# Transformer block: modulated norm, two-branch attention, shared and routed experts

A Trainium2 kernel in raw Bass, and a series of changes to it. Each change is traced through the code, then its result is given.

The kernel runs a whole block: modulated normalisation, a two-branch attention mixer, then a feed-forward stage with a shared expert and 64 routed experts. Sync, Pool, ACT, DVE and PE each run their own program, and only semaphores order them; an instruction's increment fires on its completion. A router on PE and DVE ranks the experts into the columns of `etab`, which the sync engine reads to load weights into a ring of `NRING` = 5 slots that reuse earlier buffers. The blocks of `COLS` then pass through gather, gate-up, activation and down projection, and Pool adds the results by indirect DMA to `a["out"]` or `sum_dram`. `join_sums` folds `sum_dram`, which starts as the shared expert's rows, into `a["out"]`, and `overflow_blocks` handles the blocks beyond `NM`.

## The inputs

The reference program's inputs, by name, type and shape:

~~~text
x: float32 [1, 512, 1024]
c: float32 [1, 1024]
ada_w: float32 [1, 1024, 6144]
ada_b: float32 [1, 6144]
mix_norm_g: float32 [1, 1024]
w_in: float32 [1, 1024, 5128]
b_fgate: float32 [1, 8]
qn_a: float32 [1, 64]
kn_a: float32 [1, 64]
qn_b: float32 [1, 64]
kn_b: float32 [1, 64]
rel_bias: float32 [1, 8, 257]
w_proj_a: float32 [1, 512, 1024]
w_proj_b: float32 [1, 512, 1024]
w_out: float32 [1, 1024, 1024]
ffn_norm_g: float32 [1, 1024]
w_router: float32 [1, 1024, 64]
router_bias: float32 [1, 64]
w_gate_e: float32 [1, 64, 1024, 256]
w_up_e: float32 [1, 64, 1024, 256]
w_down_e: float32 [1, 64, 256, 1024]
w_gate_s: float32 [1, 1024, 256]
w_up_s: float32 [1, 1024, 256]
w_down_s: float32 [1, 256, 1024]
~~~

## The kernel

This version passes the check below. Parts that the changes do not touch are left out, as marked.

~~~python
import contextlib
import numpy as np
import concourse.bass as bass
from concourse import mybir
P = 128
D = 1024
S = 512
DH = 64
HA = 8
NH = 16
NT = S // P
KD = D // P
E = 64
NG = 8
TOPG = 4
TOPK = 8
F = 256
EPS = 1e-6
ROUTED_SCALE = 2.5
REL = 128
NTAB = 2 * REL + 1
EXT = 384
N_ADA = 6 * D
HC = 256
SEG = 512
DA = DH + 2
NRING = 5
NFULL = 30
SECOND = (2, 3, 4, 5, 6)
NMAIN = E + len(SECOND)
NEXT = 44
NBLK = NMAIN + NEXT
OVER_GROUPS, OVER_PAIRS = 5, 4
TAIL = 4
NWIDE, NARROW = 14, 96
def block_order():
    first = [(0,), (1,), (2,), (64,), (30, 31), (3,), (4,), (65, 66), (32, 33), (5,), (6,), (67, 68), (34, 35)]
    full = [(j,) for j in range(7, NFULL - TAIL)]
    half = [(j, j + 1) for j in range(36, E, 2)]
    rest, n = [], 0
    for at, cols in enumerate(full):
        rest.append(cols)
        while n < len(half) and (n + 1) * len(full) <= (at + 1) * len(half):
            rest.append(half[n])
            n += 1
    return first + rest + [(j,) for j in range(NFULL - TAIL, NFULL)]
COLS = block_order()
NM = len(COLS)
LOADS = [c for cols in COLS for c in cols if c < E]
def expert_column(c):
    return c if c < E else SECOND[c - E]
USES = [[LOADS.index(expert_column(c)) for c in cols] for cols in COLS]
LAST = [max(n for n, qs in enumerate(USES) if q in qs) for q in range(E)]
COPIES = [sum(len(cols) for cols in COLS[:n]) for n in range(NM + 1)]
PAIRS = [COPIES[n] - n for n in range(NM + 1)]
def sum_order():
    into, singles = [], 0
    for n, cols in enumerate(COLS):
        if len(cols) == 2:
            into.append((0, 1))
        elif n >= NM - TAIL:
            into.append((0,))
        else:
# ... lines 64 to 66 left out
INTO = sum_order()
def sums_before(a, n):
    return sum(a in into for into in INTO[:n]) + (a == 0 and n > NM - TAIL)
NEG = -1e30
NOTOK = 1024.0
T_HI, T_LO, W_1, W_2, W_3, NCOL = range(6)
SLN = 3
C_ID, C_TEX, C_TIN, C_ONE, C_SLOT = 0, 128, 256, 384, 512
C_TOK2, C_M, C_E, C_LOW, C_SC, C_NEG1 = 640, 648, 692, 693, 757, 765
C_CJ, C_CAP, C_LT, C_BR, C_BC = 893, 893 + NMAIN, 957 + NMAIN, 1021 + NMAIN, 1085 + NMAIN
C_N = 1086 + NMAIN
# ... lines 78 to 107 left out
def build(nc, a):
    f32, i32, bf16 = mybir.dt.float32, mybir.dt.int32, mybir.dt.bfloat16
    ALU, ACT, AX = mybir.AluOpType, mybir.ActivationFunctionType, mybir.AxisListType
    st = contextlib.ExitStack()
    with st:
        def sb(name, shape, dt=f32):
            return st.enter_context(nc.sbuf_tensor(name, shape, dt))
        def sem(name):
            return st.enter_context(nc.semaphore(name))
        h2_dram = nc.dram_tensor("h2_rows", (S, D), f32).ap()
        sum_dram = nc.dram_tensor("second_sum", (S, D), f32).ap()
        ext_dram = nc.dram_tensor("bias_rows", (P, HA, EXT), f32).ap()
        cst = sb("cst", [P, C_N])
        R_XM = sb("R_XM", [P, 8192])
        R_HT = sb("R_HT", [P, 4096])
        R_Z = sb("R_Z", [P, 12288])
        R_G = sb("R_G", [P, 8192])
        R_WT = sb("R_WT", [P, 12800])
        R_S = sb("R_S", [P, 3616])
        R_A = sb("R_A", [P, 1024])
        R_W, R_T = R_WT[:, 0:8192], R_WT[:, 8192:12800]
        X = R_XM[:, 0:4096].rearrange("p (t n) -> p t n", t=NT)
        MOD = R_XM[:, 4096:8192].rearrange("p (r n) -> p r n", r=4)
        HT = R_HT[:, :].rearrange("p (k s) -> p k s", k=KD)
        Z = R_Z[:, :].rearrange("p (r t n) -> p r t n", r=3, t=NT)
        G = R_G[:, :].rearrange("p (r t n) -> p r t n", r=2, t=NT)
        WR = R_W[:, :].rearrange("p (b k n) -> p b k n", b=2, k=KD)
        AD = R_T[:, 0:4096].rearrange("p (b k n) -> p b k n", b=2, k=KD)
        AF = [R_Z[:, 2048 * u:2048 * (u + 1)].rearrange("p (k n) -> p k n", k=KD) for u in range(6)]\
            + [AD[:, 0], AD[:, 1]]
        ROWS = R_A[0:32, 0:P]
        ACC = R_A[:, :].rearrange("p (b n) -> p b n", b=4)
        HROW = R_S[:, 0:2048].rearrange("p (b n) -> p b n", b=2)
        JUNK = R_S[:, 2048:3072]
        SQT = R_S[:, 0:2048].rearrange("p (t n) -> p t n", t=NT)
        GN = R_G[:, 0:1024]
        QKT = R_HT[0:DA, 0:2048].rearrange("p (b r s) -> p b r s", b=2, r=2)
        PTS = R_HT[:, 2048:3328]
        TB = R_A[:, :].rearrange("p (b s) -> p b s", b=2)
        T4 = R_T[:, :].rearrange("p (h s) -> p h s", h=9)
        PB = R_S[:, 0:2560].rearrange("p (b s) -> p b s", b=2)
        QS = R_S[:, 2560:3616].rearrange("p (b r t d) -> p b r t d", b=2, r=2, t=NT)
        YT = R_T[:, 0:4096].rearrange("p (k s) -> p k s", k=KD)
        WPA = R_W[:, 0:4096].rearrange("p (k n) -> p k n", k=4)
        WPB = R_W[:, 4096:8192].rearrange("p (k n) -> p k n", k=4)
        MT = HT
        WO = R_Z[:, 0:8192].rearrange("p (k n) -> p k n", k=KD)
        H2T = YT
        WSGU = R_W[:, 0:4096].rearrange("p (g k n) -> p k g n", g=2, k=KD)
        WSD = R_G[:, 5632:7680].rearrange("p (k n) -> p k n", k=2)
        SROW = R_HT[:, 2048:4096].rearrange("p (b n) -> p b n", b=2)
        SCALED = R_G[:, 4096:5120]
        WRT = R_W[:, 6144:6656].rearrange("p (k n) -> p k n", k=KD)
        SILS = R_S[:, 1024:2048].rearrange("p (t n) -> p t n", t=NT)
        ACTS = R_S[:, 2048:3072].rearrange("p (t n) -> p t n", t=NT)
        RX = R_HT[:, 0:NBLK * 10].bitcast(bf16).rearrange("p (j t c) -> p j t c", j=NBLK, t=NT)
        PM = R_HT[:, 1400:1400 + 4 * NBLK].rearrange("p (j t) -> p j t", j=NBLK)
        def tab(at):
            return R_HT[:, at:at + 256].rearrange("p (t e) -> p t e", t=NT)
        SC, BI, MB, RP, SEL, WT, Q1 = (tab(1856 + 256 * n) for n in range(7))
        M8 = R_A[:, 512:768].rearrange("p (g v) -> p g v", g=32)
        GT = R_HT[:, 3392:3648].rearrange("p (t g u) -> p t g u", t=NT, g=NG)
        GE = R_HT[:, 3648:3904].rearrange("p (t g u) -> p t g u", t=NT, g=NG)
        SCT = R_A[0:E, 0:512]
        Q1T, WTT = R_A[0:E, 0:512], R_A[0:E, 512:1024]
        WX = [R_Z[:, 0:6144], R_Z[:, 6144:12288], R_XM[:, 0:6144], R_WT[:, 0:6144], R_WT[:, 6144:12288]]
        WGU = [w[:, 0:4096].rearrange("p (g k n) -> p k g n", g=2, k=KD) for w in WX]
        WDN = [w[:, 4096:6144].rearrange("p (k n) -> p k n", k=2) for w in WX]
        XG = R_G[:, 0:2048].rearrange("p (b n) -> p b n", b=2)
        XT = R_G[:, 2048:4096].rearrange("p (b k s) -> p b k s", b=2, k=KD)
        SIL = R_G[:, 4096:4608].rearrange("p (b n) -> p b n", b=2)
        AR = R_G[:, 4608:5120].rearrange("p (b n) -> p b n", b=2)
        AT = R_G[:, 5120:5632].rearrange("p (b k s) -> p b k s", b=2, k=2)
        OB = R_G[:, 5632:7680].rearrange("p (b n) -> p b n", b=2)
        AH = R_S[:, 0:512].bitcast(bf16).rearrange("p (b t s) -> p b t s", b=2, t=NT)
# ... lines 183 to 186 left out
        QKG = sb("QKG", [P, 2, 2, DH])
        RQ = sb("RQ", [P, 2, NT, NH])
        bfg = sb("bfg", [P, HA])
        rbias = sb("rbias", [P, E])
        TABS = R_G[:, 1024:1024 + HA * NTAB].rearrange("p (h n) -> p h n", h=HA)
        EXTS = R_G[:, 4096:4096 + HA * EXT].rearrange("p (h n) -> p h n", h=HA)
        WF = sb("WF", [P, KD, HA])
        FZ = sb("FZ", [P, 4, NT, HA])
        CUM = sb("CUM", [P, 2, NT, NH])
# ... lines 196 to 201 left out
        OH = sb("OH", [E, 2, NBLK])
        RK = sb("RK", [E, 3, E])
# ... lines 204 to 211 left out
        PS = st.enter_context(nc.psum_tensor("PS", [P, 8, 512], f32))
# ... lines 213 to 236 left out
        s_pt, s_ptd, s_pta, s_pv, s_y = map(sem, (
            "probs_transposed", "pt_ready_dve", "pt_ready_act", "pv_done", "y_ready"))
        s_yt, s_yted, s_ytea, s_wp, s_u, s_m, s_mt, s_mte, s_wo, s_o, s_x2 = map(sem, (
            "y_transposed", "yt_ready_dve", "yt_ready_act", "w_proj_loaded", "u_done", "m_ready",
            "m_transposed", "mt_ready", "w_out_loaded", "out_done", "x2_ready"))
        s_ss2, s_h2, s_h2t, s_h2te, s_ws, s_rt, s_sct, s_sc = map(sem, (
            "x2_root_ready", "h2_row_ready", "h2_transposed", "h2t_ready", "shared_loaded",
            "router_done", "router_scores_ready", "router_scores_turned"))
        s_hb = [sem(f"h2_written{b}") for b in range(2)]
        s_sgu, s_ssil, s_sact, s_sat, s_sate, s_sdn, s_sx = map(sem, (
            "shared_gu_done", "shared_silu_ready", "shared_act_ready", "shared_at_done",
            "shared_at_ready", "shared_down_done", "shared_added"))
        s_sel, s_pos, s_q1, s_ob, s_oend, s_oh1, s_tr, s_trd, s_xm, s_tabs = map(sem, (
            "selected", "positions_done", "slots_ready", "over_counts_ready", "over_ends_done",
            "over_onehot_ready", "tables_transposed", "tables_ready_t", "ext_tables_done", "tables_ready"))
        s_rxc = sem("token_columns_ready")
        s_w12 = sem("weight_parts_added")
        s_xgi = sem("gather_buffers_set")
        s_wgu = [sem(f"gate_up_loaded{n}") for n in range(NRING)]
        s_wd = [sem(f"down_loaded{n}") for n in range(NRING)]
        s_slc, s_high = sem("slot_columns_copied"), sem("upper_tokens_ready")
        s_gat = [sem(f"gathered{b}") for b in range(2)]
        s_sum = [sem(f"added_to_sum{n}") for n in range(2)]
        s_ah, s_ohd, s_sl, s_xt, s_xtd, s_xta, s_gu, s_silu, s_act, s_at, s_ate, s_dn, s_oe, s_ri = map(sem, (
            "onehot_ready", "slots_done", "slot_rows_ready", "x_transposed", "xt_ready_dve",
            "xt_ready_act", "gu_done", "silu_ready", "act_ready", "act_transposed", "at_ready",
            "down_done", "o_ready", "row_index_ready"))
        s_out = sem("residual_written")
        s_sout = [sem(f"shared_written{b}") for b in range(2)]
        s_etab = sem("main_experts_ready")
        s_idle = sem("idle")
        s_dch, s_ach, s_pch = map(sem, ("dve_chain", "act_chain", "pool_chain"))
        block = st.enter_context(nc.Block())
        def need(eng, s, value):
            if isinstance(value, int) and value <= 0:
                return
            eng.wait_ge(s, value)
        def overflow_blocks(eng, nblk, body):
            with eng.Fori(0, OVER_GROUPS) as g:
                with eng.If(2 * OVER_PAIRS * g + NM < nblk):
                    with eng.Fori(0, OVER_PAIRS) as q:
                        for b in range(2):
# ... lines 279 to 281 left out
        def always(eng, j):
            return contextlib.nullcontext()
        def columns(j):
            return COLS[j] if isinstance(j, int) and j < NM else (j + (NMAIN - NM),)
        def weights(i, j, b):
            if isinstance(j, int) and j < NM:
                return [(q % NRING, q // NRING + 1) for q in USES[j]]
            return [(b, i + (E // NRING + 2 - NM // 2))]
        def rows(j):
            return NARROW if isinstance(j, int) and j < NM and NWIDE <= COLS[j][0] < NFULL else P
        def pairs(j):
            return PAIRS[j] if isinstance(j, int) and j <= NM else PAIRS[NM]
        def copies(j):
            return j + pairs(j)
        def sums(n, j):
            if isinstance(j, int) and j <= NM:
                return 16 * sums_before(n, j)
            return 16 * (j + (sums_before(0, NM) - NM))
        class Chain:
            def __init__(self, eng, s):
                self.eng, self.s, self.base, self.n = eng, s, 0, 0
            def __call__(self, ins):
                self.n += 1
                ins.then_inc(self.s, 1)
                self.eng.wait_ge(self.s, self.base + self.n)
            def enter(self, i, first, per):
                if not isinstance(i, int):
                    self.saved = self.base + self.n
                    self.base, self.n = self.saved + (i - first) * per, 0
                    self.per = per
                else:
                    self.saved = None
            def leave(self, count):
                if self.saved is not None:
                    assert self.n == self.per, self.n
                    self.base, self.n = self.saved + count * self.per, 0
        w_in, ada_w = a["w_in"], a["ada_w"]
        BY_DVE, BY_PE = (0, 2, 3, 5, 6, 7), (1, 4)
        PE_ORDER = (1, 0, 2, 3, 4, 5, 6, 7)
        ADA_COLS = ([HC * u for u in range(8)]
                    + [3 * D + HC * u for u in range(8)]
                    + [2 * D + HC * u for u in range(4)] + [5 * D + HC * u for u in range(4)])
        W_COLS = []
# ... lines 325 to 327 left out
        def settle(eng):
            eng.sem_inc(s_idle, 1)
        def by_line(ap, k):
            return ap.rearrange("p (d k) -> p d k", k=k)
        def bc(ap, shape):
            return ap.to_broadcast(shape)
        @block.sync
        def _(sp):
            for row, src in ((0, a["c"]), (8, a["mix_norm_g"]), (16, a["ada_b"][0:2 * D])):
                src = src.rearrange("o (k p) -> (o k) p", p=P) if row == 0 else src.rearrange("(k p) -> k p", p=P)
                sp.dma_start(ROWS[row:row + src.shape[0], :], src).then_inc(s_rows, 16)
            sp.dma_start(cst[:, 0:P], a["consts"][:, 0:P]).then_inc(s_id, 16)
            def ada_step(u):
                return ada_w[:, ADA_COLS[u]:ADA_COLS[u] + HC].rearrange("(k p) n -> p k n", p=P)
            def load_ada(u):
                sp.wait_ge(s_acc, u - 3)
                sp.dma_start(AD[:, u % 2], ada_step(u)).then_inc(s_ada[u % 2], 16)
            def load_w(c):
                if c >= 2:
                    sp.wait_ge(s_proj, 4 * (c - 1))
                sp.dma_start(WR[:, c % 2], w_in[:, W_COLS[c]:W_COLS[c] + SEG].rearrange(
                    "(k p) n -> p k n", p=P)).then_inc(s_w[c % 2], 16)
            def first_ada(u):
                sp.dma_start(AF[u], ada_step(u)).then_inc(s_af[u], 16)
            for u in range(2):
                first_ada(u)
            for t in range(NT):
                sp.dma_start(X[:, t, :], a["x"][P * t:P * (t + 1), :]).then_inc(s_x[t], 16)
            sp.dma_start(cst[:, P:C_N], a["consts"][:, P:C_N]).then_inc(s_cst, 16)
            for u in range(2, 8):
                first_ada(u)
# ... lines 359 to 364 left out
            for n, at in enumerate((3 * D, 4 * D, 2 * D, 5 * D)):
                sp.dma_start(MOD[:, n, :], a["ada_b"][at:at + D].rearrange("(o d) -> o d", o=1)
                             .to_broadcast([P, D])).then_inc(s_modb, 16)
            sp.dma_start(GN, a["ffn_norm_g"].rearrange("(o d) -> o d", o=1).to_broadcast([P, D])).then_inc(s_gn, 16)
# ... lines 369 to 382 left out
            for c in range(6, 10):
                load_w(c)
            sp.wait_ge(s_proj, 36)
            sp.dma_start(WPA, a["w_proj_a"].rearrange("(k p) n -> p k n", p=P)).then_inc(s_wp, 16)
            sp.wait_ge(s_proj, 40)
            sp.dma_start(WPB, a["w_proj_b"].rearrange("(k p) n -> p k n", p=P)).then_inc(s_wp, 16)
            sp.wait_ge(s_yt, 8)
            sp.dma_start(WO, a["w_out"].rearrange("(k p) n -> p k n", p=P)).then_inc(s_wo, 16)
            sp.wait_ge(s_u, 8)
            sp.dma_start(R_W[:, 6144:6656], a["w_router"].rearrange("(p k) n -> p (k n)", p=P)).then_inc(s_ws, 16)
            sp.dma_start(R_W[:, 0:2048], a["w_gate_s"].rearrange("(p k) n -> p (k n)", p=P)).then_inc(s_ws, 16)
            sp.dma_start(R_W[:, 2048:4096], a["w_up_s"].rearrange("(p k) n -> p (k n)", p=P)).then_inc(s_ws, 16)
            sp.wait_ge(s_m, 8)
            sp.dma_start(R_G[:, 5632:7680], a["w_down_s"].rearrange("(p k) n -> p (k n)", p=P)).then_inc(s_ws, 16)
            for t in range(NT):
                sp.wait_ge(s_h2, t + 1)
                sp.dma_start(h2_dram[P * t:P * (t + 1), :], HROW[:, t % 2]).then_inc(s_hb[t % 2], 16)
                sp.dma_start(a["out"][P * t:P * (t + 1), :], X[:, t, :]).then_inc(s_out, 16)
            def load_gate_up(n, e):
                sp.dma_start(WX[n][:, 0:2048], a["w_gate_e"][bass.ds(e, 1)].rearrange(
                    "o (p k) n -> p (o k n)", p=P)).then_inc(s_wgu[n], 16)
                sp.dma_start(WX[n][:, 2048:4096], a["w_up_e"][bass.ds(e, 1)].rearrange(
                    "o (p k) n -> p (o k n)", p=P)).then_inc(s_wgu[n], 16)
            def load_down(n, e):
                sp.dma_start(WX[n][:, 4096:6144], a["w_down_e"][bass.ds(e, 1)].rearrange(
                    "o (p k) n -> p (o k n)", p=P)).then_inc(s_wd[n], 16)
            def expert(c):
                return sp.value_load(etab[0:1, bass.ds(c, 1)], min_val=0, max_val=E - 1)
            sp.wait_ge(s_o, 8)
            for q in range(2):
                load_gate_up(q, q)
                load_down(q, q)
            sp.wait_ge(s_etab, 1)
            for q in range(2, E):
                n, e = q % NRING, expert(LOADS[q])
# ... lines 418 to 428 left out
                load_down(n, e)
            sp.wait_ge(s_tabs, 1)
            nblk = sp.value_load(nover[0:1, 0:1], min_val=0, max_val=NEXT - 4) + NM
            def load_overflow(i, b):
                j = 2 * i + b
                e = expert(j + (NMAIN - NM))
                sp.wait_ge(s_gu, j - 1)
                load_gate_up(b, e)
                sp.wait_ge(s_dn, 2 * (j - 1))
                load_down(b, e)
            overflow_blocks(sp, nblk, load_overflow)
        @block.gpsimd
        def _(pool):
# ... lines 442 to 480 left out
            pool.tensor_copy(RX[:, :, :, 0:2], bc(cst[:, C_TOK2:C_TOK2 + 8].rearrange(
                "p (t c) -> p t c", t=NT).unsqueeze(1), [P, NBLK, NT, 2])).then_inc(s_rxc, 1)
            pool.wait_ge(s_mt, 8)
            pool.wait_ge(s_ss2, 4)
# ... lines 485 to 497 left out
            def add_rows(n, index, part):
                pool.indirect_dma_start(
                    out=sum_dram if n else a["out"],
                    out_offset=bass.IndirectOffsetOnAxis(ap=index[0:part.shape[0], 0:1], axis=0),
                    in_=part, in_offset=None, compute_op=ALU.add,
                    bounds_check=S - 1, oob_is_err=False).then_inc(s_sum[n], 16)
# ... lines 504 to 516 left out
            def join_sums():
                pool.wait_ge(s_sum[1], sums(1, NM))
                pool.wait_ge(s_sum[0], sums(0, NM - TAIL))
                pool.dma_start(a["out"], sum_dram, accum_op=ALU.add, max_dma_last_dim=4 * D).then_inc(s_sum[0], 16)
            for j in range(4):
# ... lines 522 to 524 left out
            for b in range(2):
                pool.wait_ge(s_sout[b], 32)
            for j in range(NM):
                gather(j + 4, j % 2)
# ... lines 529 to 531 left out
            def move_overflow(i, b):
                gather(2 * i + b + 4, b)
                scatter(i, b)
# ... lines 535 to 539 left out
        def _(act):
# ... lines 541 to 559 left out
            def x_row(t):
                if t >= 2:
                    act.wait_ge(s_xpose, 2 * t - 2)
                act.activation(HROW[:, t % 2], X[:, t, :], ACT.Copy, scale=ssx[:, 8 + t:9 + t]).then_inc(s_hrow, 1)
# ... lines 564 to 577 left out
            def take_qkv(r, half):
                for t in range(NT):
                    act.wait_ge(s_proj, 8 * r + 4 * half + t + 1)
                    act.activation(Z[:, bass.ds(r, 1), t, SEG * half:SEG * (half + 1)].rearrange("p o n -> p (o n)"),
                                   PS[:, t, :], ACT.Copy).then_inc(s_zfree, 1)
            take_qkv(0, 0)
            act.wait_ge(s_e, 1)
            link(act.activation(FZ[:, 2], FZ[:, 1], ACT.Exp))
            act.activation(FZ[:, 3], FZ[:, 2], ACT.Ln, bias=cst[:, C_SC + 2:C_SC + 3]).then_inc(s_e, 1)
            take_qkv(0, 1)
            with act.Fori(1, 3) as r:
                for half in range(2):
                    take_qkv(r, half)
            act.wait_ge(s_ss, 4)
            act.activation(RQ[:, 0], RQ[:, 0], ACT.Sqrt, bias=cst[:, C_SC + 1:C_SC + 2]).then_inc(s_root, 1)
            act.activation(RQ[:, 1], RQ[:, 1], ACT.Sqrt, scale=1.0 / DH, bias=cst[:, C_SC:C_SC + 1]).then_inc(s_root, 1)
            act.wait_ge(s_mod2, 1)
            act.wait_ge(s_extw, 16)
# ... lines 596 to 602 left out
            def take_qkt(h, b):
                need(act, s_s, 3 * (h - 1))
                for r in range(2):
                    act.wait_ge(s_tq, 2 * h + 1 + r)
                    act.activation(QKT[:, b, r, :], PS[0:DA, 4 + r, :], ACT.Copy).then_inc(s_qkev, 1)
            def exps(h, b):
                act.wait_ge(s_nmx, h + 1)
                need(act, s_y, h - 1)
                for i in range(NT):
                    at = P * (i * (i + 1) // 2)
                    act.activation(PB[:, b, at:at + P * (i + 1)], PB[:, b, at:at + P * (i + 1)], ACT.Exp,
                                   bias=mx[:, b, 1, i:i + 1], accum_out=sm[:, b, 0, i:i + 1]).then_inc(s_exp, 1)
            def take_pt3(h):
                act.wait_ge(s_pt, 4 * h + 4)
                act.activation(PTS[:, 768:1280], PS[:, 7, :], ACT.Copy).then_inc(s_pta, 1)
# ... lines 618 to 623 left out
            def heads(i):
                for b in range(2):
                    h = 2 * i + 1 + b
                    take_qkt(h + 2, 1 - b)
                    exps(h + 1, b)
                    take_pt3(h)
# ... lines 630 to 647 left out
            def take_h2t(t):
                for n in range(2 * t, 2 * t + 2):
                    act.wait_ge(s_h2t, n + 1)
                    act.activation(H2T[:, 4 * (n % 2):4 * (n % 2) + 4, P * t:P * t + P],
                                   PS[:, 4 + n % 4, :].rearrange("p (k s) -> p k s", k=4), ACT.Copy).then_inc(s_h2te, 1)
            for t in range(NT):
                act.wait_ge(s_x2, 2 * t + 2)
                link(act.activation(G[:, 0, t, :], X[:, t, :], ACT.Square, accum_out=ssx[:, t:t + 1]))
                act.activation(ssx[:, 4 + t:5 + t], ssx[:, t:t + 1], ACT.Sqrt, scale=1.0 / D,
                               bias=cst[:, C_SC:C_SC + 1]).then_inc(s_ss2, 1)
                if t:
                    take_h2t(t - 1)
# ... lines 660 to 667 left out
            def shared_at(t):
                act.wait_ge(s_sat, t + 1)
                need(act, s_sdn, 2 * (t - 1))
                act.activation(AT[:, t % 2], PS[:, 6, 0:F].rearrange("p (k s) -> p k s", k=2), ACT.Copy)\
                    .then_inc(s_sate, 1)
            def take_xt(j, b):
                act.wait_ge(s_xt, j + 1)
                need(act, s_gu, j - 1)
                act.activation(XT[:, b, 4:8, :], PS[:, 5, :].rearrange("p (k s) -> p k s", k=4), ACT.Copy)\
                    .then_inc(s_xta, 1)
            def silu(j, b):
                act.wait_ge(s_gu, j + 1)
                need(act, s_act, j - 1)
                act.activation(SIL[:, b, :], PS[:, b, 0:F], ACT.Silu).then_inc(s_silu, 1)
            def take_at(j, b):
                act.wait_ge(s_at, j + 1)
                need(act, s_dn, 2 * (j - 1))
                act.activation(AT[:, b], PS[:, 6, 0:F].rearrange("p (k s) -> p k s", k=2), ACT.Copy)\
                    .then_inc(s_ate, 1)
# ... lines 687 to 692 left out
            for t in range(NT):
                act.wait_ge(s_sx, max(4, 2 * t + 2))
                act.dma_start(sum_dram[P * t:P * (t + 1), :], SROW[:, t % 2]).then_inc(s_sout[t % 2], 16)
            act.wait_ge(s_tabs, 1)
            nblk = act.value_load(nover[0:1, 0:1], min_val=0, max_val=NEXT - 4) + NM
            def step(i, b, more):
                j = 2 * i + b
                take_at(j, b)
                with more(act, j + 1):
                    silu(j + 1, 1 - b)
                take_xt(j + 2, b)
            def if_block(eng, j):
                return eng.If(j < nblk)
# ... lines 706 to 710 left out
        def _(dve):
# ... lines 712 to 728 left out
            def mod_add(u, at):
                dve.tensor_tensor(MOD[:, at // D, at % D:at % D + HC], MOD[:, at // D, at % D:at % D + HC],
                                  PS[:, 4 + (u % 4) // 2, HC * (u % 2):HC * (u % 2) + HC], ALU.add).then_inc(s_madd, 1)
# ... lines 732 to 772 left out
            dve.wait_ge(s_gn, 16)
            dve.scalar_tensor_tensor(MOD[:, 1, :], MOD[:, 1, :], 1.0, GN, ALU.add, ALU.mult).then_inc(s_mod2, 1)
            dve.wait_ge(s_cum, 1)
            cps = PS[:, 7, 0:32].rearrange("p (t h) -> p t h", t=NT)
# ... lines 777 to 779 left out
            def qk(r, half):
                return Z[:, r, :, SEG * half:SEG * (half + 1)].rearrange("p t (h d) -> p t h d", h=HA)
# ... lines 782 to 813 left out
            def take_pt(h, i):
                dve.wait_ge(s_pt, 4 * h + i + 1)
                at = P * (i * (i + 1) // 2)
                dve.tensor_copy(PTS[:, at:at + P * (i + 1)], PS[:, 6 + i % 2, 0:P * (i + 1)]).then_inc(s_ptd, 1)
# ... lines 818 to 849 left out
            for n in range(8):
                t, cols = n // 2, slice(512 * (n % 2), 512 * (n % 2) + 512)
                dve.wait_ge(s_u, n + 1)
                for r in range(2):
                    link(dve.tensor_tensor(G[:, r, t, cols], G[:, r, t, cols], PS[:, 2 * (n % 2) + r, :], ALU.mult))
                dve.tensor_tensor(G[:, 0, t, cols], G[:, 0, t, cols], G[:, 1, t, cols], ALU.add).then_inc(s_m, 1)
            def h2_rows(t):
                dve.wait_ge(s_ss2, t + 1)
# ... lines 858 to 862 left out
                link(dve.scalar_tensor_tensor(row, by_line(X[:, t, :], KD), ssx[:, 8 + t:9 + t],
                                              by_line(MOD[:, 1, :], KD), ALU.mult, ALU.mult))
                dve.tensor_tensor(row, row, by_line(MOD[:, 0, :], KD), ALU.add).then_inc(s_h2, 1)
            for n in range(8):
                t, cols = n // 2, slice(512 * (n % 2), 512 * (n % 2) + 512)
                dve.wait_ge(s_o, n + 1)
                link(dve.tensor_tensor(SCALED[:, cols], PS[:, n % 4, :], MOD[:, 2, cols], ALU.mult))
                dve.tensor_tensor(X[:, t, cols], X[:, t, cols], SCALED[:, cols], ALU.add).then_inc(s_x2, 1)
                if n % 2 and t:
                    h2_rows(t - 1)
# ... lines 873 to 909 left out
            dve.sem_inc(s_q1, 1)
            link(dve.tensor_tensor(RK[:, 0, :], PS[0:E, 4, 320:384], cst[0:E, C_BR:C_BR + E], ALU.add))
            link(dve.tensor_tensor(ob[:, 6:7], PS[0:E, 4, 256:257], cst[0:E, C_BC:C_BC + 1], ALU.add))
            link(dve.tensor_scalar(RK[:, 1, :], RK[:, 0, :], ob[:, 6:7], None, ALU.is_gt))
            link(dve.scalar_tensor_tensor(RK[:, 2, :], RK[:, 0, :], ob[:, 6:7], cst[0:E, C_LT:C_LT + E],
                                          ALU.is_equal, ALU.mult))
            link(dve.tensor_tensor(RK[:, 1, :], RK[:, 1, :], RK[:, 2, :], ALU.add))
            link(dve.tensor_reduce(ob[:, 7:8], RK[:, 1, :], AX.X, ALU.add))
            link(dve.tensor_scalar(OH[:, 0, 0:NMAIN], cst[0:E, C_CJ:C_CJ + NMAIN], ob[:, 7:8], None, ALU.is_equal))
            link(dve.tensor_tensor(RK[:, 2, :], OH[:, 0, 0:E], cst[0:E, C_CAP:C_CAP + E], ALU.mult))
            link(dve.tensor_reduce(ob[:, 8:9], RK[:, 2, :], AX.X, ALU.add))
            link(dve.tensor_tensor(ob[:, 9:10], PS[0:E, 4, 256:257], ob[:, 8:9], ALU.subtract))
            link(dve.tensor_scalar(ob[:, 0:1], ob[:, 9:10], 0.5, None, ALU.is_gt))
            link(dve.tensor_scalar(ob[:, 1:2], ob[:, 9:10], float(P) + 0.5, None, ALU.is_gt))
            link(dve.tensor_scalar(ob[:, 2:3], ob[:, 9:10], 2.0 * P + 0.5, None, ALU.is_gt))
            link(dve.tensor_tensor(ob[:, 3:4], ob[:, 0:1], ob[:, 1:2], ALU.add))
            dve.tensor_tensor(ob[:, 3:4], ob[:, 3:4], ob[:, 2:3], ALU.add).then_inc(s_ob, 1)
            for n, (dst, bank) in enumerate(((Q1T, 5), (WTT, 6))):
                dve.wait_ge(s_tr, n + 1)
                dve.tensor_copy(dst, PS[0:E, bank, :]).then_inc(s_trd, 1)
            link(dve.tensor_scalar(OH[:, 1, E:NMAIN], OH[:, 0, E:NMAIN], float(P), None, ALU.mult))
            dve.wait_ge(s_oend, 1)
            dve.tensor_copy(etab[:, 0:NMAIN], PS[0:1, 7, 256:256 + NMAIN]).then_inc(s_etab, 1)
            late, m40 = slice(NMAIN, NBLK), cst[0:E, C_M:C_M + NEXT]
            link(dve.tensor_copy(ob[:, 4:5], PS[0:E, 7, 0:1]))
            link(dve.tensor_tensor(ob[:, 5:6], ob[:, 4:5], ob[:, 3:4], ALU.subtract))
            link(dve.tensor_scalar(OH[:, 0, late], m40, ob[:, 5:6], None, ALU.is_ge))
            link(dve.scalar_tensor_tensor(OH[:, 0, late], m40, ob[:, 4:5], OH[:, 0, late], ALU.is_lt, ALU.mult))
            link(dve.tensor_scalar(OH[:, 1, late], m40, ob[:, 5:6], float(P), ALU.subtract, ALU.mult))
            dve.scalar_tensor_tensor(OH[:, 1, late], OH[:, 1, late], ob[:, 8:9], OH[:, 0, late], ALU.add, ALU.mult)\
                .then_inc(s_oh1, 1)
            def shared_act(t):
                dve.wait_ge(s_ssil, t + 1)
                dve.tensor_tensor(ACTS[:, t, :].rearrange("p (k d) -> p d k", k=2), by_line(SILS[:, t, :], 2),
                                  by_line(PS[:, t, F:2 * F], 2), ALU.mult).then_inc(s_sact, 1)
            for t in range(NT):
                shared_act(t)
            dve.wait_ge(s_xm, 1)
            dve.wait_ge(s_rxc, 1)
            link(dve.tensor_copy(PM, PS[:, 4, 0:NT * NBLK].rearrange("p (t m) -> p m t", t=NT)))
            w = PS[:, 5, 0:NT * NBLK].rearrange("p (t m) -> p m t", t=NT)
            link(dve.tensor_copy(RX[:, :, :, W_1], w))
            link(dve.tensor_tensor(wres, w, RX[:, :, :, W_1], ALU.subtract))
            link(dve.tensor_copy(RX[:, :, :, W_2], wres))
            link(dve.tensor_tensor(wres, wres, RX[:, :, :, W_2], ALU.subtract))
            link(dve.tensor_copy(RX[:, :, :, W_3], wres))
            link(dve.tensor_copy(nover[:, :], PS[0:1, 7, NBLK:NBLK + 1]))
            dve.tensor_copy(etab[:, NMAIN:NBLK], PS[0:1, 7, NMAIN:NBLK]).then_inc(s_tabs, 1)
            def shared_rows(t):
                if t >= 2:
                    dve.wait_ge(s_sout[t % 2], 16)
                for n in range(2 * t, 2 * t + 2):
                    cols = slice(512 * (n % 2), 512 * (n % 2) + 512)
                    dve.wait_ge(s_sdn, n + 1)
                    dve.tensor_tensor(SROW[:, t % 2, cols], PS[:, (0 if t == 1 else 2) + n % 2, :], MOD[:, 3, cols],
                                      ALU.mult).then_inc(s_sx, 1)
            def onehot(j, b):
                need(dve, s_ohd, j - 1)
                cols = columns(j)
                if len(cols) == 1:
                    dve.tensor_tensor(AH[:, b], bc(cst[:, C_SLOT:C_SLOT + P].unsqueeze(1), [P, NT, P]),
                                      bc(PM[:, bass.ds(cols[0], 1), :].rearrange("p o t -> p (o t)").unsqueeze(2),
                                         [P, NT, P]), ALU.is_equal).then_inc(s_ah, 1)
                else:
                    h = P // 2
                    dve.tensor_tensor(AH[:, b].rearrange("p t (c s) -> p t c s", c=2),
                                      bc(cst[:, C_SLOT:C_SLOT + h].unsqueeze(1).unsqueeze(1), [P, NT, 2, h]),
                                      bc(PM[:, cols[0]:cols[0] + 2, :].rearrange("p c t -> p t c").unsqueeze(3),
                                         [P, NT, 2, h]), ALU.is_equal).then_inc(s_ah, 1)
            def slots(j, b):
                def col(c):
                    return slx[:, bass.ds(j % 8, 1), c:c + 1].rearrange("p o c -> p (o c)")
# ... lines 982 to 999 left out
            def take_xt(j, b):
                dve.wait_ge(s_xt, j + 1)
                need(dve, s_gu, j - 1)
                dve.tensor_copy(XT[:, b, 0:4, :], PS[:, 4, :].rearrange("p (k s) -> p k s", k=4)).then_inc(s_xtd, 1)
            def mul(j, b):
                dve.wait_ge(s_silu, j + 1)
                need(dve, s_at, j - 1)
                dve.tensor_tensor(AR[:, b, :].rearrange("p (k d) -> p d k", k=2), by_line(SIL[:, b, :], 2),
                                  by_line(PS[:, b, F:2 * F], 2), ALU.mult).then_inc(s_act, 1)
            def take_o(i, j, b):
# ... lines 1010 to 1023 left out
                for half in range(2):
                    dve.wait_ge(s_dn, 2 * j + 1 + half)
                    dve.scalar_tensor_tensor(OB[:, b, 512 * half:512 * half + 512], PS[:, 2 + half, :],
                                             slx[:, bass.ds(j % 8, 1), 2:3].rearrange("p o c -> p (o c)"),
                                             MOD[:, 3, 512 * half:512 * half + 512], ALU.mult, ALU.mult)\
                        .then_inc(s_oe, 1)
            dve.wait_ge(s_tabs, 1)
            for b in range(2):
                dve.wait_ge(s_hb[b], 32)
# ... lines 1033 to 1056 left out
            def if_block(eng, j):
                return eng.If(j < nblk)
# ... lines 1059 to 1063 left out
        def _(pe):
            mm = pe.matmul
            def spread(us):
                for u in us:
                    ins = mm(PS[:, 4 + (u % 4) // 2, HC * (u % 2):HC * (u % 2) + HC], ones, ACC[:, u % 4],
                             start=True, stop=True)
                ins.then_inc(s_ones, len(us))
# ... lines 1071 to 1073 left out
            def turn(dst_bank, src, ready):
                for k in range(4):
                    ins = pe.transpose(PS[:, dst_bank, P * k:P * k + P], src[:, P * k:P * k + P], ident)
                ins.then_inc(ready, 1)
            def turn_row(t):
                pe.wait_ge(s_hrow, t + 1)
                for half in range(2):
                    need(pe, s_ht, 2 * t - 1 + half)
                    turn(6 + half, HROW[:, t % 2, 512 * half:512 * half + 512], s_xpose)
# ... lines 1083 to 1235 left out
            def turn_m(t):
                if t == 0:
                    pe.wait_ge(s_ytea, 4)
                pe.wait_ge(s_m, 2 * t + 2)
                for half in range(2):
                    need(pe, s_mte, 2 * t + half - 3)
# ... lines 1242 to 1247 left out
            def turn_h2(t):
                pe.wait_ge(s_h2, t + 1)
                for half in range(2):
                    need(pe, s_h2te, 2 * t + half - 3)
                    turn(4 + (2 * t + half) % 4, HROW[:, t % 2, 512 * half:512 * half + 512], s_h2t)
            for n in range(8):
                t, half = n // 2, n % 2
                if half == 0:
                    pe.wait_ge(s_mte, 2 * t + 2)
                pe.wait_ge(s_m, 7 if n < 2 else 8)
                need(pe, s_x2, n - 3)
                for k in range(KD):
# ... lines 1260 to 1266 left out
            def shared_gate_up(t):
                need(pe, s_x2, 5 + t)
                for k in range(KD):
                    ins = mm(PS[:, t, :].rearrange("p (g n) -> p g n", g=2), H2T[:, k, P * t:P * t + P], WSGU[:, k],
                             start=k == 0, stop=k == KD - 1)
                ins.then_inc(s_sgu, 1)
            pe.wait_ge(s_h2te, 4)
            pe.wait_ge(s_ws, 64)
            shared_gate_up(0)
            turn_h2(2)
            turn_h2(3)
            pe.wait_ge(s_h2te, 8)
            for k in range(KD):
                ins = mm(PS[0:E, 4, :], WRT[:, k, :], H2T[:, k, :], start=k == 0, stop=k == KD - 1)
            ins.then_inc(s_rt, 1)
            pe.wait_ge(s_sct, 1)
# ... lines 1283 to 1288 left out
            for t in range(NT):
                for j in range(t + 1):
                    mm(PS[:, 4, E * t:E * t + E], cst[:, C_TEX:C_TEX + P] if j == t else ones, SEL[:, j, :],
                       start=j == 0, stop=j == t)
            for j in range(NT):
                mm(PS[0:E, 4, 320:384], ones[:, 0:E], SEL[:, j, :], start=j == 0, stop=j == NT - 1)
            for j in range(NT):
                ins = mm(PS[0:E, 4, 256:257], SEL[:, j, :], ones[:, 0:1], start=j == 0, stop=j == NT - 1)
            ins.then_inc(s_pos, 1)
            pe.wait_ge(s_q1, 1)
            for bank, src in ((5, Q1), (6, WT)):
                for t in range(NT):
                    ins = pe.transpose(PS[0:E, bank, P * t:P * t + P], src[:, t, :], ident)
                ins.then_inc(s_tr, 1)
            shared_gate_up(3)
            pe.wait_ge(s_ob, 1)
            mm(PS[0:1, 7, 256:256 + NMAIN], cst[0:E, C_E:C_E + 1], OH[:, 0, 0:NMAIN], start=True, stop=True)
            mm(PS[0:E, 7, 0:1], cst[0:E, C_TIN:C_TIN + E], ob[:, 3:4], start=True, stop=True).then_inc(s_oend, 1)
            def shared_turn(t):
                pe.wait_ge(s_sact, t + 1)
                need(pe, s_sate, t)
                for k in range(2):
                    ins = pe.transpose(PS[:, 6, P * k:P * k + P], ACTS[:, t, P * k:P * k + P], ident)
                ins.then_inc(s_sat, 1)
            def shared_down(t):
                pe.wait_ge(s_sate, t + 1)
                for half in range(2):
                    if t > 1:
                        pe.wait_ge(s_sx, (3, 5)[t - 2] + half)
                    for k in range(2):
                        ins = mm(PS[:, (0 if t == 1 else 2) + half, :], AT[:, t % 2, k, :], WSD[:, k, 512 * half:512 * half + 512],
                                 start=k == 0, stop=k == 1)
                    ins.then_inc(s_sdn, 1)
# ... lines 1322 to 1324 left out
            for t in range(NT):
                at = NBLK * t
                mm(PS[:, 4, at:at + NBLK], Q1T[:, P * t:P * t + P], OH[:, 0, :], start=True, stop=False)
                mm(PS[:, 4, at + E:at + NBLK], cst[0:E, C_NEG1:C_NEG1 + P], OH[:, 1, E:NBLK], start=False, stop=True)
                mm(PS[:, 5, at:at + NBLK], WTT[:, P * t:P * t + P], OH[:, 0, :], start=True, stop=True)
            mm(PS[0:1, 7, 0:NBLK], cst[0:E, C_E:C_E + 1], OH[:, 0, :], start=True, stop=True)
            mm(PS[0:1, 7, NBLK:NBLK + 1], ob[:, 3:4], ones[0:E, 0:1], start=True, stop=True).then_inc(s_xm, 1)
            def slot_rows(j, b):
                pe.wait_ge(s_ah, j + 1)
                need(pe, s_sl, SLN * j)
                need(pe, s_high, pairs(j))
                cols = columns(j)
                for t in range(NT):
                    if len(cols) == 1:
                        ins = mm(PS[:, 7, 0:NCOL], AH[:, b, t, :],
                                 RX[:, bass.ds(cols[0], 1), t, :].rearrange("p o c -> p (o c)"),
                                 start=t == 0, stop=t == NT - 1)
                    else:
                        ins = mm(PS[:, 7, 0:2 * NCOL].rearrange("p (o c) -> p o c", o=2), AH[:, b, t, :],
                                 RX[:, cols[0]:cols[0] + 2, t, :], start=t == 0, stop=t == NT - 1)
                if len(cols) == 2:
                    h, n = P // 2, 2 * NCOL
                    for t in range(NT):
                        for c in range(2):
                            ins = mm(PS[0:h, 7, n:n + 1], AH[:, b, t, h:P], RX[:, cols[1], t, c:c + 1],
                                     start=t + c == 0, stop=t + c == NT)
                ins.then_inc(s_ohd, 1)
# ... lines 1352 to 1373 left out
            def turn_act(j, b):
                pe.wait_ge(s_act, j + 1)
                need(pe, s_ate, j)
                for k in range(2):
                    ins = pe.transpose(PS[:, 6, P * k:P * k + P], AR[:, b, P * k:P * k + P], ident)
                ins.then_inc(s_at, 1)
# ... lines 1380 to 1394 left out
            shared_down(0)
            pe.wait_ge(s_tabs, 1)
            slot_rows(0, 0)
            shared_turn(2)
# ... lines 1399 to 1401 left out
            turn_x(0, 1, 1)
            pe.wait_ge(s_sx, 2)
            gate_up(0, 0, 0)
            shared_turn(3)
            slot_rows(2, 0)
            nblk = pe.value_load(nover[0:1, 0:1], min_val=0, max_val=NEXT - 4) + NM
            def step(i, b, more):
# ... lines 1409 to 1418 left out
                if isinstance(j, int) and j == 0:
                    pe.wait_ge(s_sx, 8)
                down(i, j, b)
            def if_block(eng, j):
                return eng.If(j < nblk)
# ... lines 1424 to 1427 left out
_INS = ["x", "c", "ada_w", "ada_b", "mix_norm_g", "w_in", "b_fgate", "qn_a", "kn_a", "qn_b", "kn_b", "rel_bias",
        "w_proj_a", "w_proj_b", "w_out", "ffn_norm_g", "w_router", "router_bias", "w_gate_e", "w_up_e", "w_down_e",
        "w_gate_s", "w_up_s", "w_down_s"]
def kernel(**inputs):
# ... lines 1432 to 1435 left out
    def give(name, array):
        arrays[name] = array
        aps[name] = nc.dram_tensor(name, array.shape, mybir.dt.from_np(array.dtype), kind="ExternalInput").ap()
# ... lines 1439 to 1443 left out
    aps["out"] = nc.dram_tensor("out", (S, D), mybir.dt.float32, kind="ExternalOutput").ap()
# ... lines 1445 to 1448 left out
~~~

## The check

Each version is built for the chip and then run in the instruction-level simulator with its race detector on. The run must end, and the outputs must be finite and agree with the reference within bounds. A version can fail by a data race (a PSUM bank conflict among them), a semaphore race, a deadlock, NaN or inf, wrong values, a read of memory that it has not written, or a refusal by the build. The simulator fills memory that was never written with NaN and refuses most reads of bytes that still belong to an earlier tile.

## Change 1, to the kernel above

This one passes the check and is taken as given; a later change starts from it.

~~~diff
--- before.py
+++ after.py
@@ -263,7 +263,7 @@
             "down_done", "o_ready", "row_index_ready"))
         s_out = sem("residual_written")
         s_sout = [sem(f"shared_written{b}") for b in range(2)]
-        s_etab = sem("main_experts_ready")
+        s_main, s_etab = sem("main_experts_ranked"), sem("main_experts_ready")
         s_idle = sem("idle")
         s_dch, s_ach, s_pch = map(sem, ("dve_chain", "act_chain", "pool_chain"))
         block = st.enter_context(nc.Block())
@@ -1302,7 +1302,7 @@
                 ins.then_inc(s_tr, 1)
             shared_gate_up(3)
             pe.wait_ge(s_ob, 1)
-            mm(PS[0:1, 7, 256:256 + NMAIN], cst[0:E, C_E:C_E + 1], OH[:, 0, 0:NMAIN], start=True, stop=True)
+            mm(PS[0:1, 7, 256:256 + NMAIN], cst[0:E, C_E:C_E + 1], OH[:, 0, 0:NMAIN], start=True, stop=True).then_inc(s_main, 1)
             mm(PS[0:E, 7, 0:1], cst[0:E, C_TIN:C_TIN + E], ob[:, 3:4], start=True, stop=True).then_inc(s_oend, 1)
             def shared_turn(t):
                 pe.wait_ge(s_sact, t + 1)
~~~

## Change 2, to the kernel above

~~~diff
--- before.py
+++ after.py
@@ -31,7 +31,7 @@
 NEXT = 44
 NBLK = NMAIN + NEXT
 OVER_GROUPS, OVER_PAIRS = 5, 4
-TAIL = 4
+TAIL = 6
 NWIDE, NARROW = 14, 96
 def block_order():
     first = [(0,), (1,), (2,), (64,), (30, 31), (3,), (4,), (65, 66), (32, 33), (5,), (6,), (67, 68), (34, 35)]
~~~

The change raises `TAIL` from 4 to 6, so six full blocks instead of four close `COLS`, and `INTO` and the join of the two sums move with them. Two things are to be checked: whether the counts from `sums_before` match the increments that `add_rows` and `join_sums` make on `s_sum`, and whether `LOADS`, `USES` and `LAST` keep each weight in its ring slot until its last use.

`first` has 13 entries, `half` 14, and `full` is now `range(7, 24)` with 17, so `NM` is 13 + 17 + 14 + 6 = 50, as 13 + 19 + 14 + 4 was. From `NM - TAIL` = 44 on, all blocks are single and their `INTO` entry is `(0,)`. So `sums(1, NM)` counts nothing after block 43, and `sums(0, NM - TAIL)` covers the adds of blocks 0 to 43. `join_sums` waits for both. From n = 44 to 50, `sums_before(0, n)` rises by 7: six adds and, through `n > NM - TAIL`, the join. Each brings 16, so the counts agree.

Columns 0 to 63 each occur once, giving 64 `LOADS`; columns 64 to 68 stay in `first`. For loads 0 to 12, `LAST` is 0, 1, 3, 4, 4, 7, 7, 8, 8, 11, 11, 12, 12, always below the first block of the load five later. From block 13 on, loads follow block order, at most two a block, so load q - 5 ends before load q is used. `NM // 2` stays 25, so overflow starts at fill 14 of slots 0 and 1, after 13 fills.

Verdict: it passes the check.

Result: the version passed the check.

## Change 3, on top of change 1

~~~diff
--- before.py
+++ after.py
@@ -928,8 +928,9 @@
                 dve.wait_ge(s_tr, n + 1)
                 dve.tensor_copy(dst, PS[0:E, bank, :]).then_inc(s_trd, 1)
             link(dve.tensor_scalar(OH[:, 1, E:NMAIN], OH[:, 0, E:NMAIN], float(P), None, ALU.mult))
+            dve.wait_ge(s_main, 1)
+            dve.tensor_copy(etab[:, 0:NMAIN], PS[0:1, 7, 256:256 + NMAIN]).then_inc(s_etab, 1)
             dve.wait_ge(s_oend, 1)
-            dve.tensor_copy(etab[:, 0:NMAIN], PS[0:1, 7, 256:256 + NMAIN]).then_inc(s_etab, 1)
             late, m40 = slice(NMAIN, NBLK), cst[0:E, C_M:C_M + NEXT]
             link(dve.tensor_copy(ob[:, 4:5], PS[0:E, 7, 0:1]))
             link(dve.tensor_tensor(ob[:, 5:6], ob[:, 4:5], ob[:, 3:4], ALU.subtract))
~~~

The change moves the copy of `PS[0:1, 7, 256:256 + NMAIN]` into `etab` ahead of the wait on `s_oend` and puts it behind a wait on `s_main`. Two things are to be checked: whether that read is kept apart from the matmul writing `PS[0:E, 7, 0:1]`, and whether `etab[:, 0:NMAIN]` is complete when `s_etab` releases the sync engine's loads.

On PE the matmul into `PS[0:1, 7, 256:256 + NMAIN]` raises `s_main`, and the very next line writes `PS[0:E, 7, 0:1]` and raises `s_oend`, with no wait between them. On DVE the copy now follows `dve.wait_ge(s_main, 1)`, and `dve.wait_ge(s_oend, 1)` comes after it. `s_main` at 1 covers the first matmul only, so the second can be writing while DVE reads.

The columns, 0 and 256 to 324, are disjoint, but both lie in the 512 fp32 columns of bank 7. With `E` = 64 the matmul writes partitions 0 to 63, and DVE reads partition 0, in the same first quadrant. The Trainium skill's page "PSUM — Partial Sum Buffer" says that a PE write and a VectorE read of one bank and quadrant collide even at different addresses, and that the hardware does not arbitrate.

The table itself is whole: the first matmul makes all 69 columns, the copy takes all 69, and its completion raises `s_etab`, for which the sync engine waits. The unordered pair on bank 7 remains, a data race that a chip would suffer too.

Verdict: it fails with a data race.

Result: the version failed with a data race.

~~~text
PsumBankConflict: PSUM bank conflict (core 0): DVE READ(PS) and the earlier PE WRITE(PS) both use PSUM bank 7, partitions 0-31, and nothing orders them: the earlier instruction is PE instruction #1263 and engine DVE is only synchronized with PE instructions through #1262. Two engines may not access one 2048-byte PSUM bank within the same 32-partition quadrant at the same time, reads included and whether or not their bytes overlap (here partitions 0-63 on PE and 0-0 on DVE): the bank is one single-ported RAM per partition and the hardware does not arbitrate. On trn2 the NEFF runs to completion and NRT reports TRAINIUM_NC_ERROR_TYPE_PSUM_COLLISION (NRT_EXEC_COMPLETED_WITH_ERR, code 1004), a colliding read can return corrupted data and a colliding Activation or DVE write is mostly dropped; measured for every pairing of a PE write, an Activation read or write and a DVE read or write in one block, clean across quadrants and across banks. Order the two with a semaphore wait, or put them on different banks. (neuron-cc's scheduler fences such pairs, in a pass concourse does not run; Tile serializes the accesses to each PSUM bank.)
[cut]
~~~

## Change 4, to the kernel above

~~~diff
--- before.py
+++ after.py
@@ -954,15 +954,13 @@
             link(dve.tensor_tensor(wres, wres, RX[:, :, :, W_2], ALU.subtract))
             link(dve.tensor_copy(RX[:, :, :, W_3], wres))
             link(dve.tensor_copy(nover[:, :], PS[0:1, 7, NBLK:NBLK + 1]))
-            dve.tensor_copy(etab[:, NMAIN:NBLK], PS[0:1, 7, NMAIN:NBLK]).then_inc(s_tabs, 1)
+            dve.tensor_copy(etab[:, :], PS[0:1, 7, 0:NBLK]).then_inc(s_tabs, 1)
             def shared_rows(t):
-                if t >= 2:
-                    dve.wait_ge(s_sout[t % 2], 16)
                 for n in range(2 * t, 2 * t + 2):
                     cols = slice(512 * (n % 2), 512 * (n % 2) + 512)
                     dve.wait_ge(s_sdn, n + 1)
-                    dve.tensor_tensor(SROW[:, t % 2, cols], PS[:, (0 if t == 1 else 2) + n % 2, :], MOD[:, 3, cols],
-                                      ALU.mult).then_inc(s_sx, 1)
+                    dve.tensor_tensor(X[:, t, cols], PS[:, (0 if t == 1 else 2) + n % 2, :], MOD[:, 3, cols], ALU.mult)\
+                        .then_inc(s_sx, 1)
             def onehot(j, b):
                 need(dve, s_ohd, j - 1)
                 cols = columns(j)
~~~

The change makes the later `etab` copy cover all `NBLK` columns, and makes `shared_rows` write `X[:, t, cols]` instead of `SROW`, without its wait on `s_sout`. Two things are to be checked: whether the rewrite of `etab[:, 0:NMAIN]` is ordered against the sync engine's `value_load` reads, and whether `shared_rows` writes the rows sent to `sum_dram`, in bytes nothing else then uses.

After `sp.wait_ge(s_etab, 1)` the sync engine runs `for q in range(2, E)`, and `expert(LOADS[q])` reads one column of `etab` per trip, all below 64, beginning with `LOADS[2]` = 2. That loop's weight loads signal through `s_wgu` and `s_wd`. DVE goes from the copy raising `s_etab` to the later one through waits on `s_ssil`, `s_xm`, `s_rxc` and its own chain. None of these says that the sync engine has read a column. The later copy now writes columns 0 to 112, so it overwrites 0 to 68 with those reads unordered against it: a race on `etab`. Both copies take the same product of `C_E` and `OH[:, 0, 0:NMAIN]`, so this overlap alone would hand a chip the same numbers.

`shared_rows` holds a second fault. ACT still sends `SROW[:, t % 2]` to `sum_dram`, while the rows go to `X`, which is `R_XM[:, 0:4096]`, the gate and up bytes of `WX[2]`. It is met later: `shared_rows` is defined below the copy, so its calls follow on DVE's in-order queue.

Verdict: it fails with a data race.

Result: the version failed with a data race.

~~~text
RaceCondition: Single-core race (core 0)
WRITE(etab_sb) without proper synchronization with prior op READ(etab_sb) which is SP_sequencer instruction #82, but this WRITE is only synchronized with SP_sequencer instructions through #74.
Prior Instruction I-165 :  SP TensorLoad wait:S[main_experts_ready]>=1 out=[R[SP_tmp_load_etab_sb_164]] in=[dt.int32@etab_sb_set+2:[[113, 1], [1, 1]]] 
Current Instruction I-4514 : DVE TensorCopy wait:S[dve_chain]>=279 out=[dt.int32@etab_sb_set:[[113, 1], [1, 113]]] in=[dt.float32@PS_set+3584:[[4096, 1], [1, 113]]]  update:S[tables_ready]++1
~~~
